# A change to a kernel

A Trainium2 kernel in raw Bass. Each change is traced through the code before it is run; then its result is given, and at the end why.

## The inputs

From the reference program:

~~~python
D_MODEL = 1024
BATCH = 1
SEQ = 512
DEPTH = 1
HEAD_DIM = 64
MIX_WIDTH = D_MODEL
NSA_WIDTH = MIX_WIDTH // 2
DSA_WIDTH = MIX_WIDTH - NSA_WIDTH
NSA_HEADS = NSA_WIDTH // HEAD_DIM
NSA_KV_HEADS = 2
NSA_KV_W = NSA_KV_HEADS * HEAD_DIM
DSA_HEADS = DSA_WIDTH // HEAD_DIM
DSA_KV_HEADS = 2
DSA_KV_W = DSA_KV_HEADS * HEAD_DIM
IDX_HEADS = 4
IDX_DIM = 64
CMP_BLOCK = 32
CMP_STRIDE = 16
CMP_HIDDEN = 256
SEL_BLOCK = 64
SEL_TOPN = 16
WINDOW = 512
DSA_TOPK_MAX = 256
ROPE_THETA = 10000.0
EPS = 1e-6
Q_BLOCK = 128
SEL_Q_BLOCK = 64
NEG = -1e30
FORCE = 1e6
ATTN_SCALE = HEAD_DIM ** -0.5
IN_WIDTHS = (NSA_WIDTH, NSA_KV_W, NSA_KV_W, NSA_KV_W, NSA_KV_W, NSA_KV_W, NSA_KV_W,
             3 * NSA_HEADS, NSA_WIDTH,
             DSA_WIDTH, DSA_KV_W, DSA_KV_W, IDX_HEADS * IDX_DIM, IDX_DIM, IDX_HEADS, DSA_WIDTH)
IN_COLS = sum(IN_WIDTHS)
DEPTH_2 = 2
LRU_WIDTH = D_MODEL
LRU_BLOCKS = 8
LRU_BLOCK_W = LRU_WIDTH // LRU_BLOCKS
CONV_W = 4
LRU_C = 8.0
MLA_HEADS = 8
def setup_inputs(seed=0):
    out = dict(first_inputs(seed))
    for name, value in second_inputs(seed + 1).items():
        if name != "x":
            out[name + "_2"] = value
    return out
def setup_inputs(seed=0):
    import zlib
    import numpy as np
    out = dict(_drawn_inputs(seed))
    spreads = {}
    factors = {'norm_gain': 8.0,
     'nsa_q_gain': 8.0,
     'nsa_kc_gain': 31.504,
     'nsa_ks_gain': 8.0,
     'nsa_kw_gain': 8.0,
     'cmp_pe_k': 8.0,
     'cmp_k_b1': 29.639,
     'cmp_pe_v': 12.041,
     'cmp_v_b1': 64.0,
     'dsa_q_gain': 8.0,
     'dsa_k_gain': 8.0,
     'conv_b_2': 200.0,
     'lru_ba_2': 200.0,
     'lru_bx_2': 200.0,
     'q_norm_g_2': 64.0,
     'kv_norm_g_2': 64.0,
     'final_norm_g_2': 143.72,
     'b_ada_2': 7.228,
     'conv_w_2': 7.153,
     'lru_wa_2': 64.0,
     'lru_wx_2': 22.332,
     'lru_a_param_2': 64.0,
     'w_ffn_in_2': 8.0,
     'w_ffn_out_2': 8.0}
    for name, (base, spread) in spreads.items():
        noise = np.random.default_rng([zlib.crc32(name.encode()), seed]).standard_normal(out[name].shape)
        drawn = base * np.exp(spread * noise) if base else spread * noise
        out[name] = __import__('jax').numpy.asarray(drawn.astype(out[name].dtype))
    for name, factor in factors.items():
        out[name] = (out[name] * factor).astype(out[name].dtype)
    return out
~~~

## The kernel

This version passes the check below. Parts that the changes do not touch are left out, as marked.

~~~python
import math
from contextlib import ExitStack
import numpy as np
import concourse.bass as bass
from concourse import mybir
ALU = mybir.AluOpType
ACT = mybir.ActivationFunctionType
F32 = mybir.dt.float32
F32R = mybir.dt.float32r
BF16 = mybir.dt.bfloat16
I32 = mybir.dt.int32
AX_X = mybir.AxisListType.X
P = 128
D = 1024
KD = D // P
S = 512
NT = S // P
HEADS = 8
DH = 64
HALF = DH // 2
NCMP = 32
CMP_STRIDE, CMP_BLOCK, CMP_HID = 16, 32, 256
TOPK = 128
QK = 192
Q_RANK, KV_RANK = 256, 128
DFF = 2816
FT = DFF // P
FH = FT // 2
LAYERS = 2
LRU_C = 8.0
NEG = -1e30
TAKEN = -3.0e38
EPS = 1e-6
THETA = 10000.0
RAW_RING = 7
SPLIT_RING = 4
ADA = 48
def stream_order():
    order = []
    ada = [("ada", 0, i) for i in range(ADA)]
    for g in P1_ORDER:
        for s in range(4):
# ... lines 43 to 49 stand in the diff
    for layer in range(LAYERS):
        if layer + 1 < LAYERS:
            ada += [("ada", layer + 1, i) for i in range(ADA)]
        order += [("kvq", layer, s) for s in range(4)]
        for q in range(4):
            order += [("xl", layer, 2 * q), ("xl", layer, 2 * q + 1)]
            order += [("ga", layer, n) for n in GA_BESIDE[q]] + [("lg", layer, q)]
        order += [("ga", layer, n) for n in range(5, KD)]
        order += [("gb", layer, n) for n in range(KD)]
        order += [("uqr", layer), ("uv", layer)]
        order += [("hd", layer, n) for n in range(4)]
        if layer == 0:
            order += [ada.pop(0) for _ in MLA_ADA]
        for n in range(KD):
            order.append(("o2", layer, n))
            if layer == 0:
                order += [ada.pop(0) for _ in range((0, 1, 2, 2, 2, 1, 0, 0)[n])]
        for half in range(2):
            for f in range(half * FH, half * FH + FH):
                for kind in ("fg", "fu"):
                    order.append((kind, layer, f))
                    if ada:
                        order.append(ada.pop(0))
            for s in range(FH):
                order.append(("fo", layer, half, s))
                if ada:
# ... lines 76 to 82 stand in the diff
GA_BESIDE = ((0, 1), (2,), (3,), (4,))
P1_ORDER = (0, 1, 4, 2, 3, 5, 6)
STREAM = stream_order()
SLOT = {key: n for n, key in enumerate(STREAM)}
WEIGHTS = [key for key in STREAM if key[0] not in ("ada", "cw")]
WSLOT = {key: n for n, key in enumerate(WEIGHTS)}
assert len(STREAM) % RAW_RING == 0
def fo_slot(layer, half, n):
    return ("fo", layer, half, (n * FH + FH - 1) // 8)
def in_attention(key):
    return key[:2] == ("ada", 0) and key[2] // 8 in (0, MLA_CB)
def vector_splits(key):
    return key[0] == "gb" or (key[0] == "ga" and key[2] >= 5)
def next_norm(layer):
    return f"m{layer + 1}" if layer + 1 < LAYERS else "fin"
def mod_points():
    anchors = [("o1", n) for n in range(KD)] + [("o2", 0, n) for n in range(KD)]
    for half in range(2):
        anchors += [("fu", 0, f) for f in range(half * FH, half * FH + FH)]
        anchors += [fo_slot(0, half, n) for n in range(KD)]
    anchors = list(dict.fromkeys(anchors))
    out = {}
# ... lines 105 to 112 stand in the diff
    return out
MODS = mod_points()
PB_ADA, PCONV_W, PCONV_B, PBA, PBX, PA, PQG, PKVG, PCOLS = 0, 48, 80, 88, 96, 104, 112, 114, 115
G_Q, G_KC, G_KS, G_KW, G_QD, G_KD, G_ONE, G_ROWS = 0, 1, 2, 3, 4, 5, 6, 7
SEMAPHORES = (
    "step", "consts", "x_in0", "x_in1", "x_in2", "x_in3", "x_in4", "w0_in", "w0_lo", "gain_in", "passed", "normed", "stored", "ada", "w_hi", "square", "sq_added", "n1_added", "norm_consts", "head_sq", "head_sq_read", "ada_scaled", "ada_sum", "pool_set",
    "read_act", "full", "ca", "read_dve", "gmix", "h_hi", "lru_par", "lru_w", "topk", "iscore", "cos_sin",
    "cmp_shift", "cmp_exp", "nmax", "mix_hi", "x_new", "conv", "xc_hi", "tanh", "lru_a", "one_aa", "mult",
    "ya_gated", "c_hi", "y_full", "y_hi", "hid", "hid_hi", "x_half", "h_lo", "yb", "y_lo", "cmp_p", "xc_lo",
    "p_norm", "hid_lo", "w_used", "gated_in",
)
UNITS1 = [(b, j, g, qt) for b in (0, 1) for j in range(4) for qt in range(NT) for g in range(2)]
UNITS1 += [(2, j, g, qt) for qt in range(NT) for j in range(4) for g in range(2)]
O1_SPLITS = (75, 80, 88)
CMP_START = (32, 40, 48, 56)
CMP_MASK, CMP_EXP, CMP_NORM, CMP_TURN, CMP_MOVE, CMP_PV, CMP_ADD = 0, 1, 2, 4, 4, 6, 6
TOPK_UNITS = tuple(range(2, 50, 3))
assert len(TOPK_UNITS) == TOPK // 8
HEAD_GROUPS = {1: 384, 2: 512, 3: 512}
def head_square(g, tt):
    return NT * list(HEAD_GROUPS).index(g) + tt
def cmp_tile(u, step):
    return CMP_START.index(u - step) if u - step in CMP_START else None
T_LAG, O_LAG = 3, 4
RING = 4
def evictor(v):
    return "read_dve" if v % 4 == 3 else "read_act"
UNITS2 = [(h, qt) for h in range(HEADS) for qt in range(NT)]
def program(nc, a, known):
    note = {}
    with ExitStack() as ctx:
        base = (nc.sbuf_base + 63) // 64 * 64
        KB = 1024
        def at(name, shape, dt, off):
            return nc.alloc_sbuf_tensor_at(name, shape, dt, offset=base + int(off))
        X = at("X", [P, KD, S], F32, 0)
        HH = at("HH", [P, KD, S], F32R, 16 * KB)
        HL = at("HL", [P, KD, S], F32R, 32 * KB)
        RAW = [at(f"RAW{i}", [P, 1024], F32, (48 + 4 * i) * KB) for i in range(RAW_RING)]
        split0 = 48 + 4 * RAW_RING
        WH = [at(f"WH{i}", [P, 1024], F32R, (split0 + 8 * i) * KB) for i in range(SPLIT_RING)]
# ... lines 154 to 163 left out
        vec1 = small("vec1", [P, 3 * KD], F32)
# ... lines 165 to 215 left out
        MIX = w("MIX", [P, NT, D], F32, 8)
# ... lines 217 to 244 left out
        CQH = at("CQH", [P, 2, S], F32R, 25 * KB)
        CKH = at("CKH", [P, S], F32R, 29 * KB)
# ... lines 247 to 257 left out
        landed = [ctx.enter_context(nc.semaphore(f"slot_landed{i}")) for i in range(RAW_RING)]
        sem = {name: ctx.enter_context(nc.semaphore(name)) for name in SEMAPHORES}
        step = sem["step"]
        count = dict.fromkeys(SEMAPHORES, 0)
        def mark(name, *key, by=1):
            count[name] += by
            note[(name,) + key] = count[name]
            return by
        def value(*key):
            if known and key not in known:
                raise KeyError(key)
            return known.get(key, 1)
# ... lines 270 to 272 left out
        def ring(key):
            return SLOT[key] % RAW_RING
        def loads(key):
            return 16 * (SLOT[key] // RAW_RING + 1)
# ... lines 277 to 279 left out
        def raw(key):
            return RAW[SLOT[key] % RAW_RING]
# ... lines 282 to 289 left out
        def accumulator(layer, cb):
            return ACC3[:] if (layer, cb) == (0, MLA_CB) else ACC[:, cb % 2, :]
# ... lines 292 to 295 left out
        def _(sp):
            def load(dst, src):
                sp.dma_start(dst, src).then_inc(sem["consts"], mark("consts", by=16))
            sp.dma_start(RAW[0][:, 0:512], a["stream"][0][:, 0:512]).then_inc(sem["w0_in"], mark("w0_in", by=16))
            sp.dma_start(RAW[0][:, 512:1024], a["stream"][0][:, 512:1024]).then_inc(landed[0], 16)
            for s in range(1, 4):
                sp.dma_start(RAW[s][:], a["stream"][s]).then_inc(landed[s], 16)
            for dst, name in ((ones, "ones"), (ident, "ident")):
                sp.dma_start(dst[:], a[name]).then_inc(sem["norm_consts"], mark("norm_consts", by=16))
# ... lines 305 to 318 left out
            for s in range(4, RAW_RING):
                sp.dma_start(RAW[s][:], a["stream"][s]).then_inc(landed[s], 16)
            with sp.Fori(1, len(STREAM) // RAW_RING) as i:
                for s in range(RAW_RING):
                    sp.wait_ge(sem["passed"], i * RAW_RING + (s + 1 - RAW_RING))
                    sp.dma_start(RAW[s][:], a["stream"][bass.ds(i * RAW_RING + s, 1)].rearrange(
                        "o p c -> (o p) c")).then_inc(landed[s], 16)
# ... lines 326 to 330 left out
        def _(pool):
            at_slot = [0]
            by_vector = [None]
            def pass_through(key, ahead=SPLIT_RING - 1):
                pass_to(SLOT[WEIGHTS[min(WSLOT[key] + ahead, len(WEIGHTS) - 1)]] + 1)
            def pass_to(end):
                while at_slot[0] < end:
                    k = STREAM[at_slot[0]]
                    if in_attention(k):
                        pool.wait_ge(sem["ada_scaled"], value("ada_scaled", k[2]))
                        if k[2] % 8:
                            add_ada(k)
                    elif k[0] == "ada":
                        pool.wait_ge(sem["ada"], value("ada", *k[1:]))
                    elif k[0] == "cw":
                        pool.wait_ge(*last_use(k))
                    elif vector_splits(k):
                        mark("passed", *k)
                        at_slot[0] += 1
                        by_vector[0] = k
                        continue
                    else:
                        if by_vector[0]:
                            pool.wait_ge(sem["passed"], value("passed", *by_vector[0]))
                            by_vector[0] = None
                        pool.wait_ge(sem["w_hi"], value("w_hi", *k))
                        nc.gpsimd.tensor_tensor(lo(k)[:], raw(k)[:], hi(k)[:].bitcast(F32),
                                                ALU.subtract).then_inc(sem["passed"], mark("passed", *k))
                        at_slot[0] += 1
                        continue
                    pool.wait_ge(sem["passed"], max(1, count["passed"]))
                    pool.sem_inc(sem["passed"], 1)
                    count["passed"] += 1
                    at_slot[0] += 1
            def add_ada(k):
                i = k[2]
                acc = accumulator(0, i // 8)
                pool.wait_ge(sem["pool_set"], max(1, count["pool_set"]))
                nc.gpsimd.tensor_tensor(acc, acc, raw(k)[:], ALU.add).then_inc(sem["ada_sum"], mark("ada_sum", i))
                pool.wait_ge(sem["ada_sum"], value("ada_sum", i))
            def add_squares(tag, sq, total, key_of=None):
                for k in range(1, KD - 1):
                    if key_of:
                        pass_through(key_of(k))
                    pool.wait_ge(sem["square"], value("square", tag, k))
                    if k > 1:
                        pool.wait_ge(sem["sq_added"], value("sq_added", tag, k - 1))
                    nc.gpsimd.tensor_tensor(total[:], sq[:, 0, :] if k == 1 else total[:],
                                            sq[:, k % 2, :], ALU.add).then_inc(
                        sem["sq_added"], mark("sq_added", tag, k))
                if key_of:
                    pass_through(key_of(KD - 1))
            nc.gpsimd.memset(TKM[:], 0.0).then_inc(sem["pool_set"], mark("pool_set", "tkm"))
            nc.gpsimd.memset(VBLK[:], 0.0).then_inc(sem["pool_set"], mark("pool_set", 0))
            nc.gpsimd.memset(KC2[:], 0.0).then_inc(sem["pool_set"], mark("pool_set", 1))
            for s in range(4):
                mark("passed", *STREAM[s])
            at_slot[0] = 4
            pool.wait_ge(sem["passed"], value("passed", *STREAM[3]))
            for kv in range(2):
                pass_through(("p1", (4, 2)[kv], 3))
                pool.wait_ge(sem["consts"], value("consts", "all"))
                pool.wait_ge(sem["read_act"], value("read_act", "tc", kv))
                if kv:
                    pool.wait_ge(sem["full"], value("full", "hid", 0))
                for i in range(2):
                    src = KC2[:, :, 16 * i:16 * i + 16 * NCMP].rearrange(
                        "p g (c b t) -> p b g c t", b=8, t=2)[:, :, :, :, 0]
                    nc.gpsimd.tensor_tensor(
                        CA[:, 8 * i:8 * i + 8, :].rearrange("p b (g c) -> p b g c", g=2), src,
# ... lines 401 to 407 stand in the diff
                nc.gpsimd.memset(KT[0:DH, 2 * i + 1, :], 0.0).then_inc(sem["pool_set"], mark("pool_set", 2 + i))
            pass_through(("o1", 0), 0)
            for qt in range(NT):
                pool.wait_ge(sem["read_dve"], value("read_dve", "o", 1, UNITS1.index((2, 3, 1, qt))))
                pool.wait_ge(sem["read_act"], value("read_act", "p1", 6, qt))
                nc.gpsimd.tensor_tensor(MIX[:, qt, :], MIX[:, qt, :], Z[:, qt, :], ALU.mult).then_inc(
                    sem["gmix"], mark("gmix", qt))
            add_squares("m0", SQT, SQ2, lambda k: ("o1", k))
            for layer in range(LAYERS):
                pass_through(("gb", layer, KD - 1))
                pool.wait_ge(sem["ya_gated"], value("ya_gated", layer, KD - 1))
                pool.wait_ge(sem["passed"], max(1, count["passed"]))
                nc.gpsimd.memset(KPE[DH:P, 0, :], 0.0)
                nc.gpsimd.memset(KPE[0:DH, 1, :], 0.0).then_inc(sem["pool_set"], mark("pool_set", "kpe", layer))
                pool.wait_ge(sem["pool_set"], value("pool_set", "kpe", layer))
                pass_through(("hd", layer, 3))
                add_squares(f"f{layer}", SQT, SQ2, lambda k: ("o2", layer, k))
                add_squares(next_norm(layer), SQT, SQ2, lambda k: fo_slot(layer, 1, k))
        @block.scalar
        def _(act):
            split_next = [0]
            def split_through(key, ahead=SPLIT_RING - 1):
                last = min(WSLOT[key] + ahead, len(WEIGHTS) - 1)
                while split_next[0] <= last:
                    k = WEIGHTS[split_next[0]]
                    act.wait_ge(landed[ring(k)], loads(k))
                    if split_next[0] >= SPLIT_RING:
                        act.wait_ge(*last_use(WEIGHTS[split_next[0] - SPLIT_RING]))
                    nc.scalar.activation(hi(k)[:], raw(k)[:], ACT.Copy).then_inc(sem["w_hi"], mark("w_hi", *k))
                    split_next[0] += 1
            def evict(dst, *key, func=ACT.Copy, **kw):
                act.wait_ge(sem["full"], value("full", *key))
                b = bank_of(*key)
                n = int(np.prod(dst.shape[1:]))
                return nc.scalar.activation(dst, b[0:dst.shape[0], 0:n], func, **kw).then_inc(
                    sem["read_act"], mark("read_act", *key))
            def square(tag, k, sq):
                if tag == "n1":
                    if k >= 4:
                        act.wait_ge(sem["n1_added"], value("n1_added", tag, max(1, k - 4)))
                    dst = first_square(k)
                else:
                    if k >= 2:
                        act.wait_ge(sem["sq_added"], value("sq_added", tag, max(1, k - 2)))
                    dst = sq[:, k % 2, :]
                nc.scalar.activation(dst, X[:, k, :], ACT.Square, scale=float(D) ** -0.5).then_inc(
                    sem["square"], mark("square", tag, k))
            def norm_hi(tag, tmp, shift):
                for k in range(KD):
                    act.wait_ge(sem["normed"], value("normed", tag, k))
                    ins = nc.scalar.activation(HH[:, k, :], tmp[:, k % 2, :], ACT.Identity, bias=shift[:, k:k + 1])
                    ins.then_inc(sem["h_hi"], mark("h_hi", tag, k))
            nc.scalar.dma_start(vec1[:], a["vec1"]).then_inc(sem["gain_in"], mark("gain_in", by=16))
# ... lines 461 to 466 left out
            nc.scalar.activation(TKM[:], TKM[:], ACT.Identity)
            act.wait_ge(sem["gain_in"], value("gain_in"))
            def scaled_input(k):
                nc.scalar.activation(HH[:, k, :], X[:, k, :], ACT.Identity, scale=vec1[:, k:k + 1]).then_inc(
                    sem["h_hi"], mark("h_hi", "n1", k))
            first = ("p1", 0, 0)
# ... lines 473 to 475 left out
            nc.scalar.activation(hi(first)[:, 0:512], raw(first)[:, 0:512], ACT.Copy).then_inc(
# ... lines 477 to 479 left out
            act.wait_ge(landed[0], loads(first))
            nc.scalar.activation(hi(first)[:, 512:1024], raw(first)[:, 512:1024], ACT.Copy).then_inc(
                sem["w_hi"], mark("w_hi", *first))
            split_next[0] = 1
            for s in range(1, 4):
# ... lines 485 to 487 left out
                split_through(("p1", 0, s), 0)
            for k in range(KD):
                square("n1", k, None)
            split_through(("p1", 1, 0), 0)
# ... lines 492 to 495 left out
            nc.scalar.activation(lt[:, 1], lt[:, 0], ACT.Exp, scale=-1.0).then_inc(
                sem["lru_par"], mark("lru_par", 1))
            split_through(("p1", 1, 3), 0)
            def evict_group(g):
                split_through(("p1", g, 3), 0 if g in (2, 3, 6) else SPLIT_RING - 1)
                if g == 0:
                    act.wait_ge(step, value("rstd", "n1"))
                for tt in range(NT):
                    act.wait_ge(sem["full"], value("full", "p1", g, tt))
                    b = bank_of("p1", g, tt)
                    rstd = stat[:, 1, tt:tt + 1]
                    if g == 0:
                        nc.scalar.activation(MISC[:, tt, :], b[:, 0:384], ACT.Identity, scale=rstd)
                        nc.scalar.activation(gate[:, tt, 24:28], b[:, 408:412], ACT.Identity,
                                             scale=stat[:, 2, tt:tt + 1])
                        nc.scalar.activation(gate[:, tt, 0:24], b[:, 384:408], ACT.Sigmoid, scale=rstd).then_inc(
                            sem["read_act"], mark("read_act", "p1", g, tt))
                    elif g < 5:
                        if g in HEAD_GROUPS:
                            i = head_square(g, tt)
                            if i >= 4:
                                act.wait_ge(sem["head_sq_read"], value("head_sq_read", i - 4))
                            n = HEAD_GROUPS[g]
                            nc.scalar.activation(HSQ[:, i % 4, 0:n], b[:, 0:n], ACT.Square, scale=rstd).then_inc(
                                sem["head_sq"], mark("head_sq", i))
                        evict(G[g][:, tt, :], "p1", g, tt, func=ACT.Identity, scale=rstd)
                    else:
                        act.wait_ge(sem["iscore"], value("iscore", 3, 3))
                        evict(Z[:, tt, (g - 5) * 512:(g - 4) * 512], "p1", g, tt, func=ACT.Silu, scale=rstd)
            def relus(qt):
                n = (qt + 1) * P
                for h in range(1, 4):
                    if qt > 1:
                        act.wait_ge(sem["iscore"], value("iscore", qt - 1, h))
                    evict(RELU[:, h - 1, 0:n], "idx", qt, h, func=ACT.Relu)
            def shift_in(kv):
                act.wait_ge(sem["full"], value("full", "tc", kv))
                b = bank_of("tc", kv)
                act.wait_ge(sem["pool_set"], value("pool_set", 1))
                if kv:
                    act.wait_ge(sem["ca"], value("ca", 0, 1))
                for g in range(2):
# ... lines 538 to 543 stand in the diff
            evict_group(1)
            for i in range(3):
                evict(QIT[:, i, :] if i < 2 else KIT[:], "ti", i)
            evict_group(4)
            relus(1)
            shift_in(0)
            evict_group(2)
            relus(2)
            relus(3)
            split_through(("p1", 3, 0))
            evict(HID[0:2 * NCMP, 0, :], "hid", 0, func=ACT.Silu)
            shift_in(1)
            evict_group(3)
            split_through(("p1", 5, 1), 0)
            evict(HID[0:2 * NCMP, 1, :], "hid", 1, func=ACT.Silu)
            for kv in range(2):
                evict(HIDT[:, kv].rearrange("p c t -> p (c t)"), "ht", kv)
            evict(CK[0:2 * NCMP, 0, :], "co", 0)
            act.wait_ge(sem["full"], value("full", "co", 1))
            b = bank_of("co", 1)
            act.wait_ge(sem["pool_set"], value("pool_set", 0))
            for g in range(2):
                for r in range(4):
                    last = nc.scalar.activation(VBLK[32 * r:32 * r + 32, g, DH * r:DH * r + DH],
# ... lines 568 to 573 stand in the diff
                b = bank_of("tk", i)
                nc.scalar.activation(KT[0:DH, 2 * i, :], b[0:DH, :], ACT.Copy)
                nc.scalar.activation(KT[DH:P, 2 * i + 1, :], b[DH:P, :], ACT.Copy).then_inc(
                    sem["read_act"], mark("read_act", "tk", i))
            for i in range(4):
                evict(QNT[:, i, :], "tqn", i)
            act.wait_ge(sem["full"], value("full", "tkc"))
            b = bank_of("tkc")
            nc.scalar.activation(KCT[0:DH, :], b[0:DH, 0:NCMP], ACT.Copy)
            nc.scalar.activation(KCT[DH:P, :], b[0:DH, NCMP:2 * NCMP], ACT.Copy).then_inc(
# ... lines 584 to 603 stand in the diff
                v = u - T_LAG
                if v >= 0 and evictor(v) == "read_act":
                    if v >= RING:
                        act.wait_ge(sem["full"], value("full", "o", 1, v - RING))
                    evict(PT1[:, v % RING, 0:(UNITS1[v][3] + 1) * P], "t", 1, v)
                if u < len(UNITS1):
                    n = (UNITS1[u][3] + 1) * P
                    act.wait_ge(sem["nmax"], value("nmax", 1, u))
                    if u >= RING:
                        act.wait_ge(sem["full"], value("full", "t", 1, u - RING))
                    act.wait_ge(sem["full"], value("full", "s", 1, u))
                    b = bank_of("s", 1, u)
                    nc.scalar.activation(PR[:, u % RING, 0:n], b[:, 0:n], ACT.Exp, bias=nmax[:, u % 8:u % 8 + 1],
                                         accum_out=rsum[:, u % 8:u % 8 + 1]).then_inc(
                        sem["read_act"], mark("read_act", "s", 1, u))
                qt = cmp_tile(u, CMP_EXP)
                if qt is not None:
                    act.wait_ge(sem["cmp_shift"], value("cmp_shift", qt))
                    nc.scalar.activation(PC[:, qt % 2], PC[:, qt % 2], ACT.Exp).then_inc(
                        sem["cmp_exp"], mark("cmp_exp", qt))
                qt = cmp_tile(u, CMP_MOVE)
                if qt is not None:
# ... lines 626 to 633 stand in the diff
                nc.scalar.activation(HH[:, i, :], b[:], ACT.Copy).then_inc(sem["mix_hi"], mark("mix_hi", i))
            for n in range(KD):
                split_through(("o1", n))
                act.wait_ge(sem["x_new"], value("x_new", "m0", n))
                square("m0", n, SQT)
            for layer in range(LAYERS):
                L = layer
                def vec(col):
                    return par[:, L, col:col + 1]
                split_through(("kvq", L, 0), 0)
                norm_hi(f"m{L}", NTMP, mod[:, L, 0:KD])
                split_through(("kvq", L, 3))
                for tt in range(NT):
                    evict(KVR[:, tt, :], "kvq", L, tt)
                def decays(ns):
                    for n in ns:
                        act.wait_ge(sem["tanh"], value("tanh", L, n))
                        nc.scalar.activation(LR[:, n, :], LR[:, n, :], ACT.Exp, scale=csc[:, L, n:n + 1]).then_inc(
                            sem["lru_a"], mark("lru_a", L, n))
                def roots(ns):
                    for n in ns:
                        act.wait_ge(sem["one_aa"], value("one_aa", L, n))
                        nc.scalar.activation(YA[:, n, :], YA[:, n, :], ACT.Sqrt, scale=-1.0).then_inc(
                            sem["mult"], mark("mult", L, n))
                for q in range(4):
                    split_through(("xl", L, 2 * q))
                    for n in (2 * q, 2 * q + 1):
                        split_through(("xl", L, n))
                        act.wait_ge(sem["conv"], value("conv", L, n))
                        if n >= 2:
                            act.wait_ge(sem["full"], value("full", "li", L, n - 2))
                        nc.scalar.activation(XCH[:, n % 2, :], XC[:, n, :], ACT.Copy).then_inc(
                            sem["xc_hi"], mark("xc_hi", L, n))
                    for n in GA_BESIDE[q]:
                        split_through(("ga", L, n))
                        evict(SG[:, n, :], "ga", L, n, func=ACT.Sigmoid)
                    split_through(("lg", L, q))
                    for n in (2 * q, 2 * q + 1):
                        evict(LR[:, n, :], "lr", L, n, func=ACT.Sigmoid, bias=vec(PBA + n))
                        if n >= 4:
                            act.wait_ge(sem["gated_in"], value("gated_in", L, n - 4))
                        evict(LI[:, n % 4, :], "li", L, n, func=ACT.Sigmoid, bias=vec(PBX + n))
                        act.wait_ge(sem["read_act"], value("read_act", "lr", L, n))
                        nc.scalar.activation(YA[:, n, :], LR[:, n, :], ACT.Tanh, scale=csc[:, L, n:n + 1]).then_inc(
# ... lines 678 to 683 left out
                for n in range(5, KD):
                    split_through(("ga", L, n))
                    evict(SG[:, n, :], "ga", L, n, func=ACT.Sigmoid)
                roots(range(4, KD))
                for n in range(KD):
                    split_through(("gb", L, n))
                    act.wait_ge(sem["ya_gated"], value("ya_gated", L, n))
                    evict(SG[:, n, :], "gb", L, n, func=ACT.Sigmoid)
                for i in range(3):
                    act.wait_ge(sem["full"], value("full", "tc2", L, i))
                    b = bank_of("tc2", L, i)
                    dst = CQH[:, i, :] if i < 2 else CKH[:]
                    nc.scalar.activation(dst, b[:], ACT.Identity, scale=vec(PQG + i)).then_inc(
# ... lines 697 to 702 left out
                split_through(("uqr", L))
                for tt in range(NT):
                    evict(QRR[:, tt, :], "qr", L, tt, scale=float(QK) ** -0.5)
                split_through(("uv", L))
# ... lines 707 to 709 left out
                for h in range(2):
                    evict(QN[:, h, :], "qn", L, h, scale=float(QK) ** -0.5)
                for i in range(4):
                    evict(QRT[:, i, :], "tq", L, i)
                for u in range(len(UNITS2) + O_LAG):
# ... lines 715 to 743 left out
                    if u < len(UNITS2):
                        h, qt = UNITS2[u]
                        if L == 0 and u in MLA_ADA:
                            scale_ada(8 * MLA_CB + MLA_ADA.index(u))
                        if L == 0 and u in MLA_O2:
                            split_through(("o2", L, MLA_O2.index(u)), 0)
                        if qt == 1 and 1 <= h < HEADS - 1:
                            split_through(("hd", L, 3) if h > 1 and L == 0 else ("hd", L, (h + 1) // 2),
                                          0 if L == 0 and h > 1 else SPLIT_RING - 1 - (L == 0))
                            act.wait_ge(sem["full"], value("full", "s", 2 + L, 4 * (h - 1) + 3))
                            evict(QN[:, (h + 1) % 2, :], "qn", L, h + 1, scale=float(QK) ** -0.5)
                for n in range(KD):
                    split_through(("o2", L, n))
# ... lines 757 to 759 left out
                for half in range(2):
                    for f in range(half * FH, half * FH + FH):
                        split_through(("fg", L, f))
# ... lines 763 to 765 left out
                        split_through(("fu", L, f))
# ... lines 767 to 769 left out
                    for n in range(KD):
                        split_through(fo_slot(L, half, n))
# ... lines 772 to 778 left out
        def _(dve):
            V = nc.vector
            ada_next = [0]
            ada_list = [k for k in STREAM if k[0] == "ada" and not in_attention(k)]
            def ada_through(key, behind=1):
                while ada_next[0] < len(ada_list) and SLOT[ada_list[ada_next[0]]] <= SLOT[key] + behind:
                    ada_one()
            def ada_one():
                k = ada_list[ada_next[0]]
                _, layer, i = k
                cb, r = divmod(i, 8)
                acc = accumulator(layer, cb)
                c = vec1[:, 2 * KD + r:2 * KD + r + 1]
                dve.wait_ge(landed[ring(k)], loads(k))
                if r == 0:
                    if cb >= 2 and (layer, cb) != (0, MLA_CB + 2):
                        dve.wait_ge(sem["full"], value("full", "mod", layer, cb - 2, 1))
                    elif cb < 2 and layer:
                        dve.wait_ge(sem["full"], value("full", "mod", layer - 1, ADA // 8 - 2 + cb, 1))
                    ins = V.tensor_scalar(acc, raw(k)[:], c, None, ALU.mult)
                else:
                    dve.wait_ge(sem["ada"], value("ada", layer, i - 1))
                    ins = V.scalar_tensor_tensor(out=acc, in0=raw(k)[:], scalar=c, in1=acc, op0=ALU.mult,
                                                 op1=ALU.add)
                ins.then_inc(sem["ada"], mark("ada", layer, i))
                ada_next[0] += 1
            def mods(key):
                for layer, cb in MODS.get(key, ()):
                    cols = mod[:, layer, 8 * cb:8 * cb + 8]
                    for h in range(2):
                        dve.wait_ge(sem["full"], value("full", "mod", layer, cb, h))
                        b = bank_of("mod", layer, cb, h)
                        V.tensor_reduce(cols[:, 4 * h:4 * h + 4], b[:].rearrange("p (c k) -> p c k", c=4), AX_X,
                                        ALU.add).then_inc(sem["read_dve"], mark("read_dve", "mod", layer, cb, h))
                    dve.wait_ge(sem["read_dve"], value("read_dve", "mod", layer, cb, 1))
                    V.tensor_tensor(cols, cols, par[:, layer, PB_ADA + 8 * cb:PB_ADA + 8 * cb + 8],
                                    ALU.add).then_inc(step, 1)
                    dve.wait_ge(step, own())
                    if cb in (1, 4):
                        V.tensor_scalar(sc1[:, layer, cb // 4, :], cols, 1.0, None, ALU.add).then_inc(step, 1)
# ... lines 819 to 861 left out
            def norm(tag, tmp, gain, shift):
# ... lines 863 to 871 left out
                for k in range(KD + 1):
                    if k < KD:
                        dst = tmp(k)
                        if k >= 2 and tag != "fin":
                            dve.wait_ge(sem["h_lo"], value("h_lo", tag, k - 2))
                        ins = V.scalar_tensor_tensor(out=dst, in0=X[:, k, :], scalar=gain[:, k:k + 1], in1=b[:],
# ... lines 878 to 885 left out
            def tables(tab, cs, row, scale, parts=P):
                nt = cs.shape[2]
                g = [spread(gains[0:parts, row, HALF * i:HALF * i + HALF], "p (o d) -> p o d", [parts, nt, HALF])
                     for i in range(2)]
                for out, src, s, gi in ((tab[:, 0, :, 0:HALF], 0, scale, 0), (tab[:, 0, :, HALF:DH], 0, scale, 1),
                                        (tab[:, 1, :, 0:HALF], 1, -scale, 1), (tab[:, 1, :, HALF:DH], 1, scale, 0)):
# ... lines 892 to 910 left out
            def tmp4(i, x4, buf=None):
                _, A, B, _ = x4.shape
# ... lines 913 to 919 left out
            def head_sums(g, tt, out):
                i = head_square(g, tt)
# ... lines 922 to 925 left out
                V.tensor_reduce(out, src, AX_X, ALU.add).then_inc(sem["head_sq_read"], mark("head_sq_read", i))
                dve.wait_ge(sem["head_sq_read"], value("head_sq_read", i))
# ... lines 928 to 951 left out
            def first_lows(k):
                dve.wait_ge(sem["h_hi"], value("h_hi", "n1", k))
                V.scalar_tensor_tensor(out=HL[:, k, :], in0=X[:, k, :], scalar=vec1[:, k:k + 1],
                                       in1=HH[:, k, :].bitcast(F32), op0=ALU.mult, op1=ALU.subtract).then_inc(
                    sem["h_lo"], mark("h_lo", "n1", k))
            slot = ("p1", 0, 0)
            first_lows(0)
            dve.wait_ge(sem["w_hi"], value("w_hi", *slot, 0))
            V.tensor_tensor(lo(slot)[:, 0:512], raw(slot)[:, 0:512], hi(slot)[:, 0:512].bitcast(F32),
# ... lines 961 to 963 left out
            V.tensor_tensor(lo(slot)[:, 512:1024], raw(slot)[:, 512:1024], hi(slot)[:, 512:1024].bitcast(F32),
                            ALU.subtract).then_inc(sem["passed"], 1)
            for s in range(1, 4):
                first_lows(2 * s)
                first_lows(2 * s + 1)
                slot = ("p1", 0, s)
                dve.wait_ge(sem["w_hi"], value("w_hi", *slot))
                dve.wait_ge(sem["passed"], value("passed", "p1", 0, s - 1))
                V.tensor_tensor(lo(slot)[:], raw(slot)[:], hi(slot)[:].bitcast(F32), ALU.subtract).then_inc(
# ... lines 973 to 1021 left out
            for t in range(0, NT, 2):
                dve.wait_ge(sem["read_act"], value("read_act", "p1", 0, t + 1))
# ... lines 1024 to 1061 left out
            def rope_keys():
# ... lines 1063 to 1065 left out
                dve.wait_ge(sem["read_act"], value("read_act", "p1", 1, 3))
                for i, row in enumerate((G_KS, G_KW, G_KD)):
                    x4 = G[1][:, :, i * P:(i + 1) * P].rearrange("p a (b d) -> p a b d", d=DH)
                    tables(TAB, CS1, row, 1.0)
# ... lines 1070 to 1073 left out
            def rope_queries(g, row):
                tables(TAB, CS1, row, DH ** -0.5)
# ... lines 1076 to 1079 left out
                for t in range(NT):
                    dve.wait_ge(sem["read_act"], value("read_act", "p1", g, t))
# ... lines 1082 to 1106 left out
            def take_topk(qt):
                for _ in range(TOPK // 8):
# ... lines 1109 to 1153 left out
            for u in range(nU + O_LAG):
# ... lines 1155 to 1170 left out
                if v >= 0 and v % 2:
                    br, j, _, qt = UNITS1[v]
# ... lines 1173 to 1180 left out
                    for g in range(2):
# ... lines 1182 to 1186 left out
                        if br == 1:
                            dst = MIX[:, qt, head * DH:(head + 1) * DH]
                            V.scalar_tensor_tensor(out=dst, in0=b[:, 0:DH], scalar=cc, in1=dst, op0=ALU.mult,
                                                   op1=ALU.add).then_inc(
                                sem["read_dve"], mark("read_dve", "o", 1, unit))
                        else:
                            first = (8 + head if br else head) * DH
                            dst = MIX[:, qt, first:first + DH]
                            V.tensor_scalar(dst, b[:, 0:DH], cc, None, ALU.mult).then_inc(
                                sem["read_dve"], mark("read_dve", "o", 1, unit))
                mods(("att", u))
# ... lines 1198 to 1254 left out
            for layer in range(LAYERS):
# ... lines 1256 to 1302 left out
                def gate_in(n):
                    dve.wait_ge(sem["read_act"], value("read_act", "li", L, n))
                    V.tensor_tensor(XC[:, n, :], XC[:, n, :], LI[:, n % 4, :], ALU.mult).then_inc(
                        sem["gated_in"], mark("gated_in", L, n))
                def split_low(kind, n):
                    slot = (kind, L, n)
                    dve.wait_ge(sem["w_hi"], value("w_hi", *slot))
                    dve.wait_ge(sem["passed"], value("passed", *STREAM[SLOT[slot] - 1]))
                    V.tensor_tensor(lo(slot)[:], raw(slot)[:], hi(slot)[:].bitcast(F32), ALU.subtract).then_inc(
# ... lines 1312 to 1319 left out
                def recur(n):
# ... lines 1321 to 1324 left out
                    dve.wait_ge(sem["gated_in"], value("gated_in", L, n))
# ... lines 1326 to 1452 left out
            norm("fin", lambda k: YA[:, k, :], vec1[:, KD:2 * KD], None)
        @block.tensor
        def _(pe):
# ... lines 1456 to 1494 left out
            def dense_pair(keys, tag):
# ... lines 1496 to 1498 left out
                for k in range(KD):
# ... lines 1500 to 1506 left out
                    for i, key in enumerate(keys):
                        w_hi, _ = wpair(key, k * P, P)
# ... lines 1509 to 1512 left out
            def dense(key, chunks, x):
# ... lines 1514 to 1519 left out
                for slot in dict.fromkeys(s for s, _ in chunks):
# ... lines 1521 to 1531 left out
            def tokens(kind, slots, width, tag):
                b = []
                for s, slot in enumerate(slots):
                    halves = slot == ("p1", 0, 0)
                    order = [(tt, c) for tt in range(NT) for c in range(2)]
                    if halves:
                        order = [(tt, c) for c in range(2) for tt in range(NT)]
# ... lines 1539 to 1541 left out
                    for tt, c in order:
# ... lines 1543 to 1590 left out
            def warm(tag, i, n):
                if tag != "fin":
                    b = claim("warm", tag, i)
                    for _ in range(n):
                        nc.tensor.matmul(b[:], identb[:], keep[:], start=True, stop=True)
            def mods(key):
                for layer, cb in MODS.get(key, ()):
                    if in_attention(("ada", layer, 8 * cb + 7)):
                        pe.wait_ge(sem["ada_sum"], value("ada_sum", 8 * cb + 7))
                    else:
                        pe.wait_ge(sem["ada"], value("ada", layer, 8 * cb + 7))
                    acc = accumulator(layer, cb)
                    for h in range(2):
                        turn(("mod", layer, cb, h), [acc[:, (4 * h + c) * P:(4 * h + c + 1) * P] for c in range(4)])
            def project(g):
                tokens(("p1", g), [("p1", g, s) for s in range(4)], 412 if g == 0 else 512, "n1")
            def index(qt):
                n = (qt + 1) * P
                for h in range(4):
                    pe.wait_ge(sem["read_act"], value("read_act", "ti", 2))
                    b = claim("idx", qt, h)
                    r = slice(DH * (h % 2), DH * (h % 2) + DH)
                    full(nc.tensor.matmul(b[:, 0:n], QIT[r, h // 2, qt * P:(qt + 1) * P], KIT[r, 0:n],
                                          start=True, stop=True), "idx", qt, h)
            def hidden(kv):
# ... lines 1616 to 1618 left out
                for i in range(16):
                    slot = ("cw", kv, i // 4)
                    pe.wait_ge(landed[ring(slot)], loads(slot))
                    last = nc.tensor.matmul(b[0:2 * NCMP, 0:CMP_HID], CA[:, i, :],
                                            raw(slot)[:, (i % 4) * CMP_HID:(i % 4 + 1) * CMP_HID],
# ... lines 1624 to 1636 left out
            index(1)
            pe.wait_ge(sem["read_act"], value("read_act", "p1", 1, 3))
            turn(("tc", 0), [G[1][:, tt, 384:512] for tt in range(NT)])
            project(2)
            index(2)
            index(3)
            hidden(0)
            pe.wait_ge(sem["read_act"], value("read_act", "p1", 4, 3))
# ... lines 1645 to 1680 left out
            for u in range(nU + O_LAG):
                mods(("att", u))
# ... lines 1683 to 1887 left out
def lay_out(v):
    A = {k: np.asarray(x) for k, x in v.items()}
# ... lines 1890 to 1912 left out
    for g, cols in groups.items():
        for s, x in enumerate(rows(w[:, cols])):
            slots[("p1", g, s)] = x
# ... lines 1916 to 1920 left out
    for L in range(LAYERS):
# ... lines 1922 to 1948 left out
        ada = A["w_ada_2"][L].reshape(KD, P, 6, 1024)
        for cb in range(6):
            for k in range(KD):
                slots[("ada", L, 8 * cb + k)] = ada[k, :, cb]
# ... lines 1953 to 1960 left out
    vec1 = np.concatenate([col(A["norm_gain"][0]), col(A["final_norm_g_2"]), col(A["c_2"][0])], 1)
# ... lines 1962 to 1976 left out
    return {
        "xt": A["x"][0].T.reshape(KD, P, S).transpose(1, 0, 2), "stream": stream, "ones": np.ones((P, P), f),
        "ident": np.eye(P, dtype=f), "causal": np.where(i[None, :] <= i[:, None], 0.0, NEG).astype(f),
        "vec1": vec1, "par": par, "freq": freq[None], "pos": A["positions_2"],
# ... lines 1981 to 1983 left out
def kernel(**inputs):
# ... lines 1985 to 1988 left out
    for _ in range(2):
# ... lines 1990 to 1997 left out
~~~

## The check

Each version is built for the chip and then run in the instruction-level simulator with its race detector on. The run must end, and the outputs must be finite and agree with the reference within bounds. A version can fail by a data race, a semaphore race, a deadlock, NaN or inf, wrong values, a read of memory that it has not written, or a refusal by the build. The simulator fills memory that was never written with NaN and refuses most reads of bytes that still belong to an earlier tile.

## Change 1, to the kernel above

~~~diff
--- before.py
+++ after.py
@@ -43,7 +43,7 @@
             order.append(("p1", g, s))
             if (g, s) in ((2, 3), (5, 1)):
                 order += [("cw", g // 5, i) for i in range(4)]
-    order += [ada.pop(0) for _ in ATT_ADA]
+    order += [ada.pop(0) for _ in range(8)]
     for n in range(KD):
         order.append(("o1", n))
         order += [ada.pop(0) for _ in range((2, 3, 3, 3, 3, 2, 0, 0)[n])]
@@ -76,7 +76,7 @@
                     order.append(ada.pop(0))
         assert not ada
     return order
-ATT_ADA = tuple(range(4, 76, 9))
+MODS_ATT = 8
 MLA_ADA = (7, 9, 12, 15, 17, 20, 22, 24)
 MLA_O2 = (26, 28, 30)
 MLA_CB = 3
@@ -105,8 +105,8 @@
     for layer in range(LAYERS):
         for cb in range(ADA // 8):
             last = 8 * cb + 7
-            if layer == 0 and last < len(ATT_ADA):
-                key = ("att", ATT_ADA[last] + 4)
+            if layer == 0 and cb == 0:
+                key = ("att", MODS_ATT)
             else:
                 key = next(k for k in anchors if SLOT[k] > SLOT[("ada", layer, last)] + (k[0] not in ("o1", "o2")))
             out.setdefault(key, []).append((layer, cb))
@@ -401,7 +401,7 @@
                         pe2[:, kv, 8 * i:8 * i + 8].rearrange("p (b o q) -> p b o q", o=1, q=1).broadcast_to(
                             [P, 8, 2, NCMP]),
                         ALU.add).then_inc(sem["ca"], mark("ca", kv, i))
-            pass_through(("p1", 6, 3), 0)
+            pass_to(SLOT[("ada", 0, 7)] + 1)
             pool.wait_ge(sem["full"], value("full", "p1", 6, NT - 1))
             for i in range(3):
                 nc.gpsimd.memset(KT[DH:P, 2 * i, :], 0.0)
@@ -538,6 +538,20 @@
                     nc.scalar.activation(KC2[0:DH, g, 0:S], b[g * DH:(g + 1) * DH, :], ACT.Copy)
                     last = nc.scalar.activation(KC2[DH:P, g, 0:S - 1], b[g * DH:(g + 1) * DH, 1:S], ACT.Copy)
                 last.then_inc(sem["read_act"], mark("read_act", "tc", kv))
+            def scale_ada(i):
+                k = ("ada", 0, i)
+                cb, row = divmod(i, 8)
+                act.wait_ge(landed[ring(k)], loads(k))
+                if row:
+                    dst = raw(k)[:]
+                else:
+                    dst = accumulator(0, cb)
+                    if cb:
+                        act.wait_ge(sem["gated_in"], value("gated_in", 0, KD - 1))
+                    else:
+                        act.wait_ge(sem["head_sq_read"], value("head_sq_read", head_square(3, NT - 1)))
+                nc.scalar.activation(dst, raw(k)[:], ACT.Identity, scale=vec1[:, 2 * KD + row:2 * KD + row + 1]).then_inc(
+                    sem["ada_scaled"], mark("ada_scaled", i))
             evict_group(0)
             act.wait_ge(sem["lru_w"], value("lru_w"))
             nc.scalar.activation(lt[:, 3], lt[:, 2], ACT.Ln).then_inc(sem["lru_par"], mark("lru_par", 2))
@@ -568,6 +582,9 @@
                                                 b[32 * g:32 * g + 32, 0:DH], ACT.Copy)
             last.then_inc(sem["read_act"], mark("read_act", "co", 1))
             evict_group(5)
+            split_through(("p1", 6, 3), 0)
+            for i in range(8):
+                scale_ada(i)
             evict_group(6)
             for i in range(3):
                 act.wait_ge(sem["full"], value("full", "tk", i))
@@ -584,20 +601,6 @@
                 sem["read_act"], mark("read_act", "tkc"))
             act.wait_ge(step, value("angles"))
             nc.scalar.activation(cs2[:], cs2[:], ACT.Sin).then_inc(sem["cos_sin"], mark("cos_sin"))
-            def scale_ada(i):
-                k = ("ada", 0, i)
-                cb, row = divmod(i, 8)
-                act.wait_ge(landed[ring(k)], loads(k))
-                if row:
-                    dst = raw(k)[:]
-                else:
-                    dst = accumulator(0, cb)
-                    if cb:
-                        act.wait_ge(sem["gated_in"], value("gated_in", 0, KD - 1))
-                    else:
-                        act.wait_ge(sem["head_sq_read"], value("head_sq_read", head_square(3, NT - 1)))
-                nc.scalar.activation(dst, raw(k)[:], ACT.Identity, scale=vec1[:, 2 * KD + row:2 * KD + row + 1]).then_inc(
-                    sem["ada_scaled"], mark("ada_scaled", i))
             for u in range(len(UNITS1) + T_LAG):
                 if u in O1_SPLITS:
                     split_through(("o1", O1_SPLITS.index(u)), 0)
@@ -626,8 +629,6 @@
                     if qt >= 2:
                         act.wait_ge(sem["full"], value("full", "cpv", qt - 2))
                     evict(PTC[:, qt % 2, :], "ct", qt)
-                if u in ATT_ADA:
-                    scale_ada(ATT_ADA.index(u))
             for i in range(KD):
                 act.wait_ge(sem["full"], value("full", "tm", i))
                 b = bank_of("tm", i)
~~~

### Trace

1. The hunks in order.
 - `stream_order`: `range(8)` replaces `ATT_ADA`, so the stream takes the same eight ada slots at the same place.
 - Constants: `ATT_ADA` goes and `MODS_ATT = 8` comes in.
 - `mod_points`: the modulation for (layer 0, cb 0) moves to ("att", 8). It was `ATT_ADA[7] + 4` = 67 + 4 = 71.
 - GpSimd: `pass_to(SLOT[("ada", 0, 7)] + 1)` replaces the pass through ("p1", 6, 3). This touches RAW, ACC, `passed`, `ada_scaled` and `ada_sum`.
 - ScalarE: `scale_ada` is defined earlier with the same body.
 - ScalarE: between `evict_group(5)` and `evict_group(6)` there is a split through ("p1", 6, 3) and then `scale_ada(0..7)`.
 - ScalarE: the old definition goes.
 - ScalarE: the calls inside the attention loop go.

2. Stream positions, by hand. `P1_ORDER` is 0, 1, 4, 2, 3, 5, 6. Groups 0, 1, 4, 2 take slots 0-15, cw 0 takes 16-19, and group 3 takes 20-23. (5,0) and (5,1) take 24-25, cw 1 takes 26-29, (5,2) and (5,3) take 30-31, and group 6 takes 32-35. Ada 0..7 take 36-43, and ("o1", 0) is 44. `range(4, 76, 9)` has 4, 13, 22, 31, 40, 49, 58, 67, which is eight entries. The stream is therefore unchanged, and so is `len(STREAM) % RAW_RING`. `MODS_ATT` is bound before `MODS = mod_points()` runs. Every printed use of `ATT_ADA` is removed.

3. Can the eight ada slots block a ring of seven? Slots 36 and 43 share RAW[1]. The SP load of slot k waits for `passed` at k - 6, so ada 7 needs `passed` >= 37, meaning slot 36 is passed. `scale_ada(7)` waits `landed[ring(k)]`, and slot 36 is passed only by GpSimd after `ada_scaled` 0. Had GpSimd kept the old stop at slot 35 and then waited for `full` of ("p1", 6, 3), it would have passed slot 36 only after that wait. The new `pass_to(44)` puts the pass of slot 36 before that wait. With `k[2] % 8` equal to 0 it needs only `ada_scaled` 0 and then `passed`. ScalarE issues `scale_ada(0)` before `scale_ada(7)`, so the loop opens.

4. Does GpSimd reach slot 36 without ScalarE being past the new block? It must pass 32-35, each waiting for `w_hi`. The added `split_through(("p1", 6, 3), 0)` issues those splits before the first `scale_ada`. The split of (6,3) waits for the last use of the weight four back, (5,3). ScalarE has just evicted all of group 5, so those products exist. Slot 35's load needs `passed` >= 29, which includes cw 1 slots 26-28. Their pass waits on `last_use`, whose body is left out; its evident producer is `hidden(1)`. ScalarE already waited `full` ("hid", 1) before `evict_group(5)`, and GpSimd has left its kv loop once the CA writes for kv 1 are issued. No cycle appears. The split repeated inside `evict_group(6)` finds `split_next` already past and does nothing.

5. Does `scale_ada(0)` wait for something that needs `evict_group(6)`? It waits `head_sq_read` at `head_square(3, 3)` = 4 * 2 + 3 = 11. VectorE's `head_sums(3, 3)` consumes `head_sq` 11, which `evict_group(3)` issued earlier on ScalarE. VectorE's order just before that is left out. The printed part waits only for `read_act` ("p1", g, t) of the group being rotated. Group 5 already required `iscore` (3,3), so VectorE's index scores are behind it. No printed wait on group 6 stands in front, though a left-out line could hold one.

6. Who else owns ACC's bytes at the earlier moment? The accumulator is `ACC[:, 0, :]`, and its address is left out. The wait on `head_sq_read` 11 points to an overlap with HSQ. HSQ is dead after read 11, since groups 5 and 6 are outside `HEAD_GROUPS` and write no squares. Before the change that wait was followed by `nmax` waits on the same engine; now it carries the ordering itself, and it is present in the moved body. If ACC overlapped a further early buffer that is still used after that read, such as a rope temporary, the wait would not cover it; the printed lines do not show one. HH and HL, live until group 6 is projected, are unlikely owners if ACC lies on HSQ, because HSQ was written while they were live.

7. Accumulation order. For ada 1: ScalarE scales `raw(k)` in place after `landed`. GpSimd waits `ada_scaled` 1, then `add_ada` runs on ACC and waits its own `ada_sum`. ACC was written by ScalarE at ada 0, and GpSimd already waited `ada_scaled` 0. Ada 4 and ada 7 go the same way, each addition waiting for the one before. The Trainium skill's GPSIMD page warns that consecutive Pool instructions do not order the cores; the `ada_sum` waits supply that order anyway. `pool_set` is waited at `max(1, count)`, now 3 because the KT memsets come later. Do those later memsets damage ACC? In the passing order ACC is accumulated while attention reads KT, so the two are disjoint.

8. RAW reuse. Each ada slot's `passed` increment comes after the GpSimd read completes, by the `ada_sum` wait. Slot 36 has only a ScalarE read, completed before `ada_scaled`. The SP reload waits on `passed`, so there is no overwrite race. The scale column `vec1[:, 16 + row]` is covered by the earlier `gain_in` wait. All operands are SBUF, so GpSimd touches no PSUM.

9. KT memsets and the tail of GpSimd. They still follow `full` ("p1", 6, 3), which TensorE reaches once slots 32-35 are passed, before any ada. ScalarE's group-6 evictions follow when `scale_ada(7)` ends. Then `pass_through(("o1", 0), 0)` has only slot 44 left. ScalarE splits it at u = 75, loaded once `passed` >= 38. Nothing before u = 75 depends on GpSimd after the memsets in the printed lines.

10. Modulation at u = 8 instead of 71. TensorE calls `mods(("att", 8))` at the top of its iteration; it waits `ada_sum` 7, finished in time because ScalarE issued all the scales before attention. VectorE reads the two halves with `mods(("att", u))` in iteration 8. Does the second half need VectorE to finish the first while VectorE waits for scores 8? Both u = 8 and u = 71 are inside the 96 units, so that shape is the same; `turn`, `claim` and `bank_of` are left out, so a bank phase cannot be confirmed. CMP work starts at u = 32, so it does not meet u = 8. `TOPK_UNITS` includes 8, but `topk_round` is VectorE work on the same in-order queue. Both engines use the same key, so neither misses the block.

11. Later users of ACC[:, 0]. Layer 0 cb 2 on VectorE waits `full` ("mod", 0, 0, 1), now only earlier. `scale_ada` for `MLA_CB` stays in scope for the layer loop and keeps its `gated_in` wait. The mod columns for cb 0 are written earlier and read first in `norm_hi("m0")`.

12. Weighing. The riskiest access is the early write of ACC by `scale_ada(0)`, held by the `head_sq_read` wait at 11. The ring wrap of ada 7 is closed by `scale_ada(0)`, issued before `scale_ada(7)`, and by GpSimd's pass of slot 36 after it. What remains is unseen: ACC's other neighbours, VectorE's order, and the bank claim at u = 8. No printed line leads to a failure, so the forecast is a pass.

Verdict before the run: it passes the check (chance of passing: 82 in 100).

### Result

The version passed the check. It also gave the right result on a Trainium2 chip.

## Why change 1 passed

A near version deadlocked:

~~~text
DeadlockException: Deadlock detected!
simulate(): machine quiescent with 52 timeline(s) still parked — deadlock:
  core 0 I-1532: parked on SemWait { wait: SyncWait { sync_type: semaphore, id: 100, ant_name: Some("slot_landed0"), wait_mode: sem_ge_imm, wait_value: Some(112), wait_reg: None }, receive_overhead_ns: 8 }
  core 0 I-17320: parked on SemWait { wait: SyncWait { sync_type: semaphore, id: 117, ant_name: Some("passed"), wait_mode: sem_ge_reg, wait_value: None, wait_reg: Some("SP_tmp_195") }, receive_overhead_ns: 0 }
[cut]
~~~

From that version to this one:

~~~diff
--- before.py
+++ after.py
@@ -583,4 +583,5 @@
             last.then_inc(sem["read_act"], mark("read_act", "co", 1))
             evict_group(5)
+            split_through(("p1", 6, 3), 0)
             for i in range(8):
                 scale_ada(i)
~~~

The place most likely to break is the seven-slot ring while ScalarE runs all eight `scale_ada` calls before `evict_group(6)`. Ada 6 is slot 42. It uses RAW[0], and `scale_ada(6)` waits for 16 * (42 // 7 + 1) = 112 on `slot_landed0`. SP issues that load only at `passed` >= 36, so slot 35, ("p1", 6, 3), must be passed. GpSimd passes it only after `pool.wait_ge(sem["w_hi"], value("w_hi", *k))`.

`evict_group(5)` splits three weights ahead of (5,3), which ends at (6,2). The split of (6,3) comes from the added `split_through(("p1", 6, 3), 0)`, ahead of `scale_ada(0)`.

The near version lacks only that line. There (6,3) would be split inside `evict_group(6)`, behind `scale_ada(6)` on the same queue. Its message shows I-1532 parked on `slot_landed0` at 112, exactly ada 6's wait. I-17320, on `passed` through an SP register, is likely SP's wait before loading slot 42. ScalarE waits for SP, SP for GpSimd, and GpSimd for a split that ScalarE has not yet issued. The deciding rule, that a slot's load needs the slot seven places earlier passed, comes from the code.

The trace in hindsight. The forecast was right. Step 4 decided it: the added split puts `w_hi` for (6,3) before the first `scale_ada`.

Step 4 is false in "issues those splits" for slots 32-35: `evict_group(5)` already splits (6,0) to (6,2), so the line adds (6,3) only.

Step 3 tested the wrap of ada 7 (slot 43, `passed` >= 37) but not ada 6 (slot 42, `passed` >= 36), where the near version stopped. Step 12 again names ada 7.

Step 6 has an order backwards: before the change `scale_ada(0)` ran at the end of unit 4, so the `nmax` waits of units 0 to 4 came before its wait, and that is why they could back it up.

Steps 4 (`last_use`), 5 (VectorE's order), 6 (ACC's address) and 10 (bank claim) rested on left-out lines or a guess. The simulator pass settles those doubts for its check; the correct run on the chip shows the right result there.

To carry over. When in-order work that waits on a ring of loads is moved ahead of other work on the same engine, take each wait's ring slot, find which earlier slot must be passed first, and check that whatever the release of that slot needs from this same engine is issued before the wait.
